# A change to a kernel

A Trainium2 kernel in raw Bass. Each change is traced through the code before it is run; then its result is given, and at the end why.

## The inputs

From the reference program:

~~~python
D_MODEL = 1024
BATCH = 1
SEQ = 512
DEPTH = 2
DEC_BATCH = 8
DEC_SEQ = 8
PAST_LEN = 4096
PAGE_SIZE = 128
D_FF = 2816
EPS = 1e-6
CHUNK = 128
A_GROUPS = 4
A_WIDTH = 512
A_GW = A_WIDTH // A_GROUPS
POOL_WINDOWS = (2, 4, 8, 16)
B_GROUPS = 4
B_WIDTH = 512
B_GW = B_WIDTH // B_GROUPS
POOL_BUF = 15
C_HEADS = 4
C_DQK = 128
C_DV = 256
C_QK_WIDTH = C_HEADS * C_DQK
C_V_WIDTH = C_HEADS * C_DV
MLSTM_CHUNK = 128
N_BRANCH = 3
IN_SPLITS = (A_WIDTH, A_WIDTH, B_WIDTH, C_QK_WIDTH, C_QK_WIDTH, C_V_WIDTH, C_V_WIDTH, C_HEADS, C_HEADS, N_BRANCH * D_MODEL)
IN_COLS = 7688
kernel_name = 'hybrid_gmlp_pool_mlstm_decoder_step'
_drawn_inputs = setup_inputs
def setup_inputs(seed: int = 0) -> dict:
    key = jax.random.key(seed)
    keys = jax.random.split(key, 32)
    ks = [keys[i] for i in range(32)]
    def nrm(shape, scale):
        return jax.random.normal(ks.pop(), shape, jnp.float32) * scale
    def gain(shape):
        return 1.0 + nrm(shape, 0.05)
    inp = {}
    inp['x_prompt'] = nrm((BATCH, SEQ, D_MODEL), 1.0)
    inp['x_sample'] = nrm((DEC_BATCH, DEC_SEQ, D_MODEL), 1.0)
    inp['state_pool'] = nrm((DEPTH, DEC_BATCH, POOL_BUF, B_WIDTH), 1.0)
    inp['state_mlstm_C'] = nrm((DEPTH, DEC_BATCH, C_HEADS, C_DV, C_DQK), 0.1)
    inp['state_mlstm_n'] = nrm((DEPTH, DEC_BATCH, C_HEADS, C_DQK), 0.3)
    inp['state_mlstm_m'] = nrm((DEPTH, DEC_BATCH, C_HEADS), 0.5)
    inp['ffn1_norm_pre'] = gain((DEPTH, D_MODEL))
    inp['ffn1_w_in'] = nrm((DEPTH, D_MODEL, 2 * D_FF), D_MODEL ** -0.5)
    inp['ffn1_w_down'] = nrm((DEPTH, D_FF, D_MODEL), D_FF ** -0.5)
    inp['ffn1_norm_post'] = gain((DEPTH, D_MODEL))
    inp['mix_norm_pre'] = gain((DEPTH, D_MODEL))
    inp['w_in'] = nrm((DEPTH, D_MODEL, IN_COLS), D_MODEL ** -0.5)
    inp['gmlp_ln_g'] = gain((DEPTH, A_WIDTH))
    inp['gmlp_ln_b'] = nrm((DEPTH, A_WIDTH), 0.02)
    inp['gmlp_w_s'] = nrm((DEPTH, A_GROUPS, CHUNK, CHUNK), CHUNK ** -0.5)
    inp['gmlp_b_s'] = 1.0 + nrm((DEPTH, A_GROUPS, CHUNK), 0.1)
    inp['pool_w'] = nrm((DEPTH, B_GROUPS, B_GW, B_GW), B_GW ** -0.5)
    inp['pool_scale'] = gain((DEPTH, B_WIDTH))
    inp['mlstm_i_bias'] = nrm((DEPTH, C_HEADS), 0.1)
    inp['mlstm_f_bias'] = 3.0 + nrm((DEPTH, C_HEADS), 0.5)
    inp['mlstm_norm_g'] = gain((DEPTH, C_V_WIDTH))
    inp['proj_a'] = nrm((DEPTH, A_WIDTH, D_MODEL), A_WIDTH ** -0.5)
    inp['proj_b'] = nrm((DEPTH, B_WIDTH, D_MODEL), B_WIDTH ** -0.5)
    inp['proj_c'] = nrm((DEPTH, C_V_WIDTH, D_MODEL), C_V_WIDTH ** -0.5)
    inp['w_out'] = nrm((DEPTH, D_MODEL, D_MODEL), D_MODEL ** -0.5)
    inp['mix_norm_post'] = gain((DEPTH, D_MODEL))
    inp['ffn2_norm_pre'] = gain((DEPTH, D_MODEL))
    inp['ffn2_w_in'] = nrm((DEPTH, D_MODEL, 2 * D_FF), D_MODEL ** -0.5)
    inp['ffn2_w_down'] = nrm((DEPTH, D_FF, D_MODEL), D_FF ** -0.5)
    inp['ffn2_norm_post'] = gain((DEPTH, D_MODEL))
    return inp
def setup_inputs(seed=0):
    import zlib
    import numpy as np
    out = dict(_drawn_inputs(seed))
    spreads = {}
    factors = {'gmlp_ln_b': 2.896}
    for name, (base, spread) in spreads.items():
        noise = np.random.default_rng([zlib.crc32(name.encode()), seed]).standard_normal(out[name].shape)
        drawn = base * np.exp(spread * noise) if base else spread * noise
        out[name] = jnp.asarray(drawn.astype(out[name].dtype))
    for name, factor in factors.items():
        out[name] = (out[name] * factor).astype(out[name].dtype)
    return out
~~~

## The kernel

This version passes the check below. Parts that the changes do not touch are left out, as marked.

~~~python
from contextlib import ExitStack
import concourse.bass as bass
from concourse import mybir
ALU = mybir.AluOpType
ACT = mybir.ActivationFunctionType
AX = mybir.AxisListType
F32 = mybir.dt.float32
F32R = mybir.dt.float32r
I32 = mybir.dt.int32
P = 128
EPS = 1e-6
NEG = -1e30
POOL_WINDOWS = (2, 4, 8, 16)
def trunk_program(nc, a, o):
    DEPTH, D, TWO_FF = a["ffn1_w_in"].shape
    SEQ = a["x_prompt"].shape[1]
    DB, DS = a["x_sample"].shape[0:2]
    NS = DB * DS
    T = SEQ + NS
    H = T // 2
    DF = TWO_FF // 2
    KD = D // P
    FT = DF // P
    AT = a["gmlp_ln_g"].shape[1] // P
    BT = a["pool_scale"].shape[1] // P
    HEADS, DV, DK = a["state_mlstm_C"].shape[2:5]
    CT_ = HEADS * DV // P
    VH = DV // P
    BUF = a["state_pool"].shape[2]
    NC = SEQ // P
# ... lines 31 to 33 left out
    Z_U, Z_V, Z_B, Z_Q, Z_K, Z_VAL, Z_O = 0, 4, 8, 12, 16, 20, 28
    NZ = 36
    COL_I, COL_F, COL_G = NZ * P, NZ * P + HEADS, NZ * P + 2 * HEADS
    Z_RUNS = [(Z_Q, 16), (Z_V, 4), (Z_U, 4), (Z_B, 4), (Z_O, 8)]
    Z_ORDER = [t0 + i for t0, n in Z_RUNS for i in range(n)]
    HEAD_START = 16
    CHUNK_O = 5
    CHUNK_END = NZ - (8 - CHUNK_O)
    CHUNKS = [min(8, FT - c) for c in range(0, FT, 8)]
    NCH = len(CHUNKS)
    Q_FFN1 = 0
    Q_DOWN1 = Q_FFN1 + FT
    Q_MIX = Q_DOWN1 + KD * NCH // 2
    Q_GATE = Q_MIX + 1 + NZ // 2
# ... lines 48 to 50 left out
    SLOT_USES = Q_DOWN2 + KD * NCH // 2
    PAIRS = 2 * FT + 3 * KD
    G_FFN = (0, FT + 3 * KD)
    G_MIX = FT
    DVE_STEPS = 125
    with ExitStack() as ctx:
# ... lines 57 to 60 left out
        def place(name, shape, dt, at):
            size = 4
            for s in shape[1:]:
                size *= s
            assert base <= at and at + size <= top, (name, at, size, top)
            return nc.alloc_sbuf_tensor_at(name, shape, dt, offset=at)
        TB = 4 * T
# ... lines 68 to 70 left out
        R_AT = RING_AT + 3 * 2 * KD * P * 4
        TAIL_AT = R_AT + NZ * TB
        R_END = R_AT + 2 * 22 * TB
        C_AT = R_END
# ... lines 75 to 85 left out
        a_hi = place("a_hi", [P, AT, T], F32R, R_AT + Z_V * TB)
        a_lo = place("a_lo", [P, AT, T], F32R, TAIL_AT)
        b_hi = place("b_hi", [P, BT, T], F32R, TAIL_AT + AT * TB)
        b_lo = place("b_lo", [P, BT, T], F32R, R_AT + Z_U * TB)
        c_hi = place("c_hi", [P, CT_, T], F32R, R_AT + Z_Q * TB)
        c_lo = place("c_lo", [P, CT_, T], F32R, R_AT + Z_VAL * TB)
        merged_hi = place("merged_hi", [P, KD, T], F32R, R_AT + Z_O * TB)
# ... lines 93 to 97 left out
        cursor = [C_AT]
        def small(name, shape, dt=F32):
            n = 4
            for s in shape[1:]:
                n *= s
            t = place(name, shape, dt, cursor[0])
            cursor[0] += (n + 31) // 32 * 32
            return t
# ... lines 106 to 114 left out
        NGAIN = 6 * KD + BT + CT_
        gains = small("gains", [P, DEPTH * NGAIN])
        gain = small("gain", [P, NGAIN])
# ... lines 118 to 121 left out
        G_POOL, G_HEAD = 6 * KD, 6 * KD + BT
        TMP = cursor[0]
        gate_act = [place(f"gate_act{i}", [P, T], F32, TMP + i * TB) for i in range(2)]
        prod = [place(f"prod{i}", [P, T], F32, TMP + (2 + i) * TB) for i in range(2)]
        sq = [place(f"sq{i}", [P, T], F32, TMP + (4 + i) * TB) for i in range(2)]
# ... lines 127 to 130 left out
        cursor[0] = TMP
# ... lines 132 to 160 left out
        cursor[0] = R_AT + (Z_O + CHUNK_O) * TB
# ... lines 162 to 166 left out
        assert cursor[0] <= TAIL_AT
        cursor[0] = (TAIL_AT + (2 * DB * DK + DB * VE) * 4 + 31) // 32 * 32
        s_vt = small("s_vt", [NS, VE])
        s_kw = small("s_kw", [NS, DK])
        s_den = small("s_den", [NS, 1])
        s_rec = small("s_rec", [NS, 1])
# ... lines 173 to 179 stand in the diff
        ws_s = small("ws_s", [NS, AT, NS])
# ... lines 181 to 188 stand in the diff
        seg = small("seg", [P, WID])
        win_a = small("win_a", [P, WID])
        win_b = small("win_b", [P, WID])
        prev_raw = small("prev_raw", [DB * BUF, BT * P])
# ... lines 193 to 199 stand in the diff
        def halves(t2):
            return t2.rearrange("p (b n) -> p b n", b=2)
        raw = [sem("raw0"), sem("raw1")]
        hi = [sem("hi0"), sem("hi1")]
        lo = [sem("lo0"), sem("lo1")]
        mm = [sem("mm0"), sem("mm1")]
# ... lines 206 to 217 left out
        merge1 = sem("merge1")
# ... lines 219 to 228 left out
        gated = sem("gated")
# ... lines 230 to 236 left out
        z_out = sem("z_out")
# ... lines 238 to 288 left out
        c0_done = [sem("c0_done0"), sem("c0_done1")]
# ... lines 290 to 293 left out
        wsT_s = sem("wsT_s")
# ... lines 295 to 299 left out
        ln_std = sem("ln_std")
        vn_sb = sem("vn_sb")
        vn_done = sem("vn_done")
        mix_ps = sem("mix_ps")
        a_sb = sem("a_sb")
        prev_in = sem("prev_in")
        pw_in = sem("pw_in")
        prev_ps = sem("prev_ps")
        prev_sb = sem("prev_sb")
        prow_ps = sem("prow_ps")
        prow_sb = sem("prow_sb")
        prow_done = sem("prow_done")
# ... lines 312 to 314 left out
        pmix_ps = sem("pmix_ps")
        b_sb = sem("b_sb")
        a_hi_s = sem("a_hi_s")
        a_lo_s = sem("a_lo_s")
        b_hi_s = sem("b_hi_s")
        b_lo_s = sem("b_lo_s")
        o_sig = sem("o_sig")
        c_sb = sem("c_sb")
        c_hi_s = sem("c_hi_s")
        c_lo_s = sem("c_lo_s")
        sig_s = sem("sig_s")
        merged_s = sem("merged_s")
        merged_hi_s = sem("merged_hi_s")
# ... lines 328 to 331 left out
        def cols(w, l, k0, kt, c0_, n=P):
            return w[bass.ds(l, 1), k0 * P:(k0 + kt) * P, bass.ds(c0_, n)].rearrange("a (k p) n -> p (a k) n", p=P)
# ... lines 334 to 336 left out
        def apart(eng):
            eng.sem_inc(passed, 1)
# ... lines 339 to 341 left out
        def _(sp):
            def load(j, q, kt, src, n=P):
                sp.wait_ge(lo[j], q + 1)
                sp.dma_start(w_raw[:, j, 0:kt, 0:n], src).then_inc(raw[j], 16)
# ... lines 346 to 354 left out
            with sp.Fori(0, DEPTH) as l:
                q0 = l * SLOT_USES
                ffn(l, a["ffn1_w_in"], a["ffn1_w_down"], q0 + Q_FFN1)
                load(0, q0 + Q_MIX, KD, cols(a["w_in"], l, 0, KD, COL_I, HEADS), HEADS)
                load(1, q0 + Q_MIX, KD, cols(a["w_in"], l, 0, KD, COL_F, HEADS), HEADS)
                n0_ = 0
                for t0, cnt in Z_RUNS:
                    with sp.Fori(0, cnt // 2) as i:
                        for j in range(2):
                            load(j, q0 + Q_MIX + 1 + n0_ // 2 + i, KD,
# ... lines 365 to 372 stand in the diff
                    for j in range(2):
                        load(j, q0 + Q_OUT + i, KD, cols(a["w_out"], l, 0, KD, i * 2 * P + j * P))
                ffn(l, a["ffn2_w_in"], a["ffn2_w_down"], q0 + Q_FFN2)
        @block.gpsimd
        def _(pool):
# ... lines 378 to 385 left out
            pool.memset(w_hi[:, 0, :, :].bitcast(F32), 0.0).then_inc(mm[0], 1)
            pool.memset(w_hi[:, 1, :, :].bitcast(F32), 0.0).then_inc(mm[1], 1)
# ... lines 388 to 396 left out
            pool.affine_select(out=block01[:, :], in_=block01[:, :], compare_op=ALU.is_ge, fill=0.0, base=0,
                               pattern=[[-DS, DB]], channel_multiplier=1).then_inc(s_const, 1)
            pool.affine_select(out=last01[:, :], in_=last01[:, :], compare_op=ALU.not_equal, fill=1.0,
                               base=1 - DS, pattern=[[-DS, DB]], channel_multiplier=1).then_inc(s_const, 1)
            pool.wait_ge(s_const, 13)
            m3 = mask_s[:, :].rearrange("p (b t) -> p b t", b=DB)
            pool.affine_select(out=m3, in_=m3, compare_op=ALU.is_ge, fill=NEG, base=0,
                               pattern=[[-DS, DB], [0, DS]], channel_multiplier=1).then_inc(s_const, 1)
            pool.affine_select(out=block01[:, :], in_=block01[:, :], compare_op=ALU.is_ge, fill=0.0, base=DS - 1,
                               pattern=[[DS, DB]], channel_multiplier=-1).then_inc(s_const, 1)
            def lo_part(j, q, kt, n=P):
                pool.wait_ge(hi[j], q + 1)
                pool.tensor_tensor(w_lo[:, j, 0:kt, 0:n], w_raw[:, j, 0:kt, 0:n],
                                   w_hi[:, j, 0:kt, 0:n].bitcast(F32), ALU.subtract).then_inc(lo[j], 1)
            def ffn(q0):
# ... lines 412 to 414 left out
                with pool.Fori(0, KD // 2) as i:
                    for n in range(2 * NCH):
                        lo_part(n % 2, q0 + FT + i * NCH + n // 2, CHUNKS[n % NCH])
            with pool.Fori(0, DEPTH) as l:
                q0 = l * SLOT_USES
                ffn(q0 + Q_FFN1)
                lo_part(0, q0 + Q_MIX, KD, HEADS)
                lo_part(1, q0 + Q_MIX, KD, HEADS)
                with pool.Fori(0, NZ // 2) as i:
# ... lines 424 to 432 stand in the diff
                ffn(q0 + Q_FFN2)
        @block.tensor
        def _(pe):
            def transpose(out, in_, n):
                return pe.transpose(out, in_, ident[0:n, 0:n])
            def unit(j, q, kt, n_ps, rhs_hi, rhs_lo, k0=0, first=True, last=True):
                pe.wait_ge(lo[j], q + 2)
                for k in range(kt):
                    for part, (w, r) in enumerate(((w_hi, rhs_hi), (w_hi, rhs_lo), (w_lo, rhs_hi))):
                        for b in range(2):
                            ins = pe.matmul(ps[:, 2 * n_ps + b, 0:H], w[:, j, k, :],
                                            r(k0 + k)[:, b * H:(b + 1) * H],
                                            start=first and k == 0 and part == 0,
                                            stop=last and k == kt - 1 and part == 2)
                ins.then_inc(mm[j], 1)
            def first_units(l, s, q, n_ps):
                for j in range(2):
                    pe.wait_ge(lo[j], q + 2)
                for k in range(KD):
                    pe.wait_ge(h_lo_s, (l * 3 + s) * KD + k + 1)
                    for j in range(2):
# ... lines 454 to 457 left out
                        if k == KD - 1:
                            ins.then_inc(mm[j], 1)
            hh = lambda k: h_hi[:, k, :]
            hl = lambda k: h_lo[:, k, :]
# ... lines 462 to 466 left out
            def pre_norm(l, s):
                nb = l * 3 + s
                for k in range(KD):
                    pe.wait_ge(x_sq, nb * KD + k + 1)
                    sum_rows(3, sq[k % 2][:, :], k == 0, k == KD - 1).then_inc(x_ss, 1)
# ... lines 472 to 511 left out
            with pe.Fori(0, DEPTH) as l:
# ... lines 513 to 518 left out
                def z_tile(n, i=0, pair_=None, left=1):
                    pe.wait_ge(z_out, l * NZ + n + 2 * i + 2 - left)
                    unit(n % 2, q0 + Q_MIX + 1 + n // 2 + i, KD, n % 2 if pair_ is None else pair_, hh, hl)
# ... lines 522 to 531 left out
                for ch in range(NC + 1):
                    t0, n = tokens(ch)
# ... lines 534 to 547 left out
                zn = HEAD_START
                n = P
                for ch in range(NC):
                    h = ch
                    t0 = ch * P
                    cc = l * NC + ch
# ... lines 554 to 643 left out
                    pe.wait_ge(cu_sb, hs * VH + 1)
                    c0_update(1)
                    pe.wait_ge(st_sb, l * NC + ch + 1)
                    pe.wait_ge(hc_sb, cc + 1)
# ... lines 648 to 652 left out
                    pe.wait_ge(cu_sb, (hs + 1) * VH)
# ... lines 654 to 661 left out
                for i in range(HEADS * VH):
                    h, vh = i // VH, i % VH
# ... lines 664 to 671 left out
                for ch in range(NC + 1):
                    t0, n = tokens(ch)
# ... lines 674 to 676 left out
                    for g in range(AT):
                        ins = transpose(ps[0:n, bk, g * P:(g + 1) * P], z[:, Z_V + g, t0:t0 + n], P)
                    ins.then_inc(av_ps, 1)
                pe.wait_ge(wsT_s, l + 1)
                pe.matmul(ps[0:NS, 6, 0:AT * DS], rep8[:, :], wsT[0:DS, :, 0:DS], start=True, stop=True)\
                    .then_inc(wss_ps, 1)
# ... lines 683 to 689 stand in the diff
                    pe.wait_ge(vn_sb, cc + 1)
                    if ch >= 2:
                        pe.wait_ge(a_sb, cc - 1)
                    for g in range(AT):
                        out = ps[:, bk, g * n:(g + 1) * n]
                        if ch < NC:
                            bias, weights = bs_row[0:1, g, :], wsT[:, g, :]
                        else:
                            bias, weights = bs_row[0:1, g:g + 1, 0:DS].broadcast_to([1, DB, DS]), ws_s[:, g, :]
                            out_b = out.rearrange("p (b t) -> p b t", b=DB)
                        pe.matmul(out if ch < NC else out_b, ones[0:1, :], bias, start=g == 0, stop=False,
                                  skip_group_check=True)
# ... lines 702 to 739 stand in the diff
                apart(pe)
                out_tiles(l, 1, q0 + Q_OUT, [KD], lambda k: merged_hi[:, k, :],
                          lambda k: (merged_lo0 if k < KD // 2 else merged_lo1)[:, k % (KD // 2), :])
                post_norm(l, 1)
                pre_norm(l, 2)
# ... lines 745 to 747 left out
            for ch in range(NC + 1):
                t0, n = tokens(ch)
# ... lines 750 to 756 left out
        def _(act):
# ... lines 758 to 765 left out
            def pre_norm(l, s):
                nb = l * 3 + s
                for k in range(KD):
# ... lines 769 to 771 left out
                    act.activation(sq[k % 2][:, :], xT[:, k, :], ACT.Square).then_inc(x_sq, 1)
                root(2 * nb)
                for k in range(KD):
                    act.wait_ge(h_f, nb * KD + k + 1)
                    act.activation(h_hi[:, k, :], prod[k % 2][:, :], ACT.Copy).then_inc(h_hi_s, 1)
            def hi_part(j, q):
                act.wait_ge(raw[j], (q + 1) * 16)
                act.wait_ge(mm[j], q + 1)
                act.activation(w_hi[:, j, :, :], w_raw[:, j, :, :], ACT.Copy).then_inc(hi[j], 1)
# ... lines 781 to 813 left out
            for ch in range(NC + 1):
                t0, n = tokens(ch)
# ... lines 816 to 828 left out
            for ch in range(NC + 1):
                t0, n = tokens(ch)
# ... lines 831 to 839 left out
            with act.Fori(0, DEPTH) as l:
                link = Link(l)
# ... lines 842 to 848 left out
                lsl = bass.ds(l, 1)
# ... lines 850 to 859 left out
                def z_tile(n, t, i=0, pair_=None):
                    hi_part(n % 2, q0 + Q_MIX + 1 + n // 2 + i + 1)
                    dst = z[:, bass.ds(t + 2 * i, 1), :].rearrange("p a (b n) -> p (a b) n", b=2)
                    act.activation(dst, pair(n % 2 if pair_ is None else pair_), ACT.Copy).then_inc(z_out, 1)
# ... lines 864 to 887 left out
                zn = HEAD_START
                for ch in range(NC):
                    h = ch
                    t0, n = ch * P, P
                    cc = l * NC + ch
# ... lines 893 to 940 left out
                    def store_c0(vh):
                        act.wait_ge(cu_sb, hs * VH + vh + 1)
                        dst = o["C_sample"][lsl, :, h, vh * P:(vh + 1) * P, :]
                        act.dma_start(dst.rearrange("a b v k -> v (a b) k"), c0[:, vh, :, :]).then_inc(c0_done[vh], 16)
# ... lines 945 to 948 left out
                    act.wait_ge(hct_ps, cc + 1)
# ... lines 950 to 954 left out
                    act.activation(z[:, Z_VAL + VH * h:Z_VAL + VH * (h + 1), SEQ:T],
                                   ps[:, 2, 0:VH * NS].rearrange("p (c n) -> p c n", c=VH), ACT.Copy).then_inc(s_ht_sb, 1)
                    if h < HEADS - 1:
                        act.wait_ge(c0_done[0], 16 * (hs + 1))
# ... lines 959 to 962 left out
                act.activation(nT_out[:, :], ps[0:HEADS, 6, 0:P], ACT.Copy).then_inc(cT_sb, 1)
# ... lines 964 to 966 left out
                act.dma_start(o["n_prompt"][lsl, 0].rearrange("a h k -> (a h) k"), nT_out[:, :]).then_inc(c_done, 16)
                act.dma_start(o["n_sample"][lsl].rearrange("a b h k -> (a b) (h k)"), n0[:, :]).then_inc(n_done, 16)
                act.wait_ge(n_done, 16 * (l + 1))
                act.dma_start(ws_raw[:, :, :], a["gmlp_w_s"][lsl].rearrange("a g t s -> t (a g) s")).then_inc(a_in, 16)
                act.dma_start(bs_row[:, :, :], a["gmlp_b_s"][lsl]).then_inc(a_in, 16)
                act.dma_start(ln_gb[:, 0, :], a["gmlp_ln_g"][lsl, :].broadcast_to([P, AT * P])).then_inc(a_in, 16)
                act.dma_start(ln_gb[:, 1, :], a["gmlp_ln_b"][lsl, :].broadcast_to([P, AT * P])).then_inc(a_in, 16)
                act.wait_ge(c_done, 32 * (l + 1))
                act.dma_start(prev_raw[:, :], a["state_pool"][lsl].rearrange("a b r c -> (a b r) c")).then_inc(prev_in, 16)
                act.dma_start(o["pool_sample"][lsl, :, 0:BUF - DS, :], a["state_pool"][lsl, :, DS:BUF, :]).then_inc(prow_done, 16)
                for ch in range(NC + 1):
                    t0, n = tokens(ch)
                    bk = (4, 5, 4, 5, 7)[ch]
                    act.wait_ge(av_ps, l * (NC + 1) + ch + 1)
# ... lines 981 to 1004 stand in the diff
                    act.activation(seg[:, BUF:BUF + SEQ], z[:, Z_B + g, 0:SEQ], ACT.Copy)
                    ss = seg[:, BUF + SEQ:WID].rearrange("p (b r) -> p b r", b=DB)
# ... lines 1007 to 1029 stand in the diff
                            act.activation(merged_hi[:, bass.ds(2 * i + m2, 1), :].rearrange("p a n -> p (a n)"),
                                           sq[m2][:, :], ACT.Copy).then_inc(merged_hi_s, 1)
                out_tiles(l, 1, q0 + Q_OUT, 1)
                root(2 * (l * 3 + 1) + 1)
                pre_norm(l, 2)
                ffn(l, 1, q0 + Q_FFN2)
                root(2 * (l * 3 + 2) + 1)
            for ch in range(NC + 1):
                t0, n = tokens(ch)
                act.wait_ge(xo_ps, ch + 1)
                act.activation(x_in[0:n, ch, 0:512], ps[0:n, 2 * (ch % 3), :], ACT.Copy)
                act.activation(x_in[0:n, ch, 512:1024], ps[0:n, 2 * (ch % 3) + 1, :], ACT.Copy).then_inc(xo_sb, 1)
                act.wait_ge(xo_sb, ch + 1)
                dst = o["y_prompt"][0, t0:t0 + n, :] if ch < NC else o["y_sample"].rearrange("b t d -> (b t) d")
                act.dma_start(dst, x_in[0:n, ch, :]).then_inc(xo_done, 16)
# ... lines 1045 to 1048 left out
            act.wait_ge(vn_done, 16 * DEPTH)
            act.wait_ge(prow_done, 48 * DEPTH)
            for vh in range(VH):
                act.wait_ge(c0_done[vh], 16 * HEADS * DEPTH)
        @block.vector
        def _(dve):
# ... lines 1055 to 1063 left out
            def recip_root(n_ps, ri):
                dve.tensor_scalar(halves(rstd[:, :]), pair(n_ps), 1.0 / D, EPS, ALU.mult, ALU.add).then_inc(rs_var, 1)
                dve.wait_ge(rs_sqrt, ri + 1)
                dve.reciprocal(rstd[:, :], rstd[:, :]).then_inc(rs_inv, 1)
# ... lines 1068 to 1129 left out
            with dve.Fori(0, DEPTH) as l:
                link = Link(l)
# ... lines 1132 to 1210 left out
                for ch in range(NC):
                    h = ch
                    t0, n = ch * P, P
                    cc = l * NC + ch
                    hs = l * HEADS + h
                    inter, w_in = tok_exp[:, ch, 0:HEADS], tok_exp[:, ch, 64:64 + HEADS]
# ... lines 1217 to 1239 left out
                    dve.wait_ge(qk_ps, cc + 1)
                    dve.wait_ge(dt_sb, cc + 1)
                    dve.scalar_tensor_tensor(out=wt[:, :, :], in0=ps[:, 4, :].rearrange("p (h t) -> p h t", h=HEADS),
                                             scalar=QK_SCALE, in1=dt_[:, :, :], op0=ALU.mult, op1=ALU.mult).then_inc(wt_sb, 1)
                    link(c0_decay(1))
                    def two_heads(r):
# ... lines 1246 to 1249 left out
                        dve.tensor_tensor(num[:, hr, :], num[:, hr, :], ps[:, 4:6, 0:VE], ALU.add).then_inc(num_sb, 1)
# ... lines 1251 to 1256 left out
                    dve.tensor_tensor(s_num[:, :], s_num[:, :], ps[0:NS, 2, 0:VE], ALU.add).then_inc(s_num_sb, 1)
# ... lines 1258 to 1264 left out
                    def c0_add(vh):
                        dve.wait_ge(cu_ps, hs * VH + vh + 1)
                        cv = c0[:, vh, :, :]
                        dve.tensor_tensor(cv, cv, ps[:, 2:4, :].rearrange("p b (c k) -> p (b c) k", k=DK),
                                          ALU.add).then_inc(cu_sb, 1)
                    c0_add(0)
                    dve.wait_ge(st_ps, l * NC + ch + 1)
                    link(dve.tensor_tensor(state[:, :, :], state[:, :, :],
                                           decay[:, :, ch:ch + 1].broadcast_to([P, HEADS, VE]), ALU.mult))
# ... lines 1274 to 1280 stand in the diff
                                         op0=ALU.is_ge, op1=ALU.mult).then_inc(wsT_s, 1)
                dve.wait_ge(wss_ps, l + 1)
                for g in range(AT):
                    rep = ps[0:NS, 6, g * DS:(g + 1) * DS].unsqueeze(1).broadcast_to([NS, DB, DS])
                    dve.scalar_tensor_tensor(out=ws_s[:, g, :].rearrange("p (b t) -> p b t", b=DB),
                                             in0=mask_s[:, :].rearrange("p (b t) -> p b t", b=DB), scalar=-0.5, in1=rep,
                                             op0=ALU.is_ge, op1=ALU.mult)
                for ch in range(NC + 1):
                    _, n = tokens(ch)
                    dve.wait_ge(av_sb, l * (NC + 1) + ch + 1)
                    link(dve.bn_stats(ln_stats[0:n, ch, :], vn[0:n, ch, :]), True)
# ... lines 1292 to 1317 stand in the diff
                    for j in range(g + 1):
                        dst = bufs[j % 2]
                        first += step
                        link(dve.tensor_tensor(dst[:, first:WID], src[:, first:WID], src[:, first - step:WID - step], ALU.add))
                        src, step = dst, 2 * step
                    if g:
                        dve.wait_ge(pmix_ps, gg)
                    dve.scalar_tensor_tensor(out=pooled[:, 16:SEQ], in0=src[:, BUF + 16:BUF + SEQ], scalar=1.0 / w,
                                             in1=seg[:, BUF + 16:BUF + SEQ], op0=ALU.mult, op1=ALU.subtract)
                    sview = lambda t_: t_[:, BUF + SEQ:WID].rearrange("p (b r) -> p b r", b=DB)[:, :, BUF:BUF + DS]
                    dve.scalar_tensor_tensor(out=pooled[:, SEQ:T].rearrange("p (b t) -> p b t", b=DB), in0=sview(src),
                                             scalar=1.0 / w, in1=sview(seg), op0=ALU.mult, op1=ALU.subtract)
# ... lines 1330 to 1375 stand in the diff
                out_tiles(l, 1)
                post_norm(l, 1)
                pre_norm(l, 2)
                ffn(l, 1)
                post_norm(l, 2)
                assert link.n == DVE_STEPS, link.n
# ... lines 1382 to 1407 left out
~~~

## The check

Each version is built for the chip and then run in the instruction-level simulator with its race detector on. The run must end, and the outputs must be finite and agree with the reference within bounds. A version can fail by a data race, a semaphore race, a deadlock, NaN or inf, wrong values, a read of memory that it has not written, or a refusal by the build. The simulator fills memory that was never written with NaN and refuses most reads of bytes that still belong to an earlier tile.

## Change 1, to the kernel above

~~~diff
--- before.py
+++ after.py
@@ -173,7 +173,7 @@
         s_ss = small("s_ss", [NS, 1])
         s_var = small("s_var", [NS, 1])
         assert cursor[0] <= R_END
-        cursor[0] = TMP
+        cursor[0] = TMP + 2 * TB
         ln_gb = small("ln_gb", [P, 2, AT * P])
         ws_raw = small("ws_raw", [P, AT, P])
         wsT = small("wsT", [P, AT, P])
@@ -181,8 +181,8 @@
         bs_row = small("bs_row", [1, AT, P])
         vn = small("vn", [P, NC + 1, AT * P])
         ln_stats = small("ln_stats", [P, NC + 1, 6])
-        ln_mv = small("ln_mv", [P, NC + 1, 2])
-        ln_rstd = small("ln_rstd", [P, NC + 1])
+        ln_mvr = small("ln_mvr", [P, 3 * (NC + 1)])
+        ln_mv, ln_rstd = ln_mvr[:, 0:2 * (NC + 1)].rearrange("p (c v) -> p c v", v=2), ln_mvr[:, 2 * (NC + 1):]
         pool_rows_p = small("pool_rows_p", [BUF, BT * P])
         WID = BUF + SEQ + DB * (BUF + DS)
         cursor[0] = TAIL_AT
@@ -193,7 +193,7 @@
         prevT = small("prevT", [P, BT, DB * BUF])
         pooled = small("pooled", [P, T])
         pool_rows_s = small("pool_rows_s", [NS, BT * P])
-        pool_w = place("pool_w_sb", [P, BT, P], F32, TMP + 4096)
+        pool_w = place("pool_w_sb", [P, BT, P], F32, TMP + 2 * TB + 4096)
         ps = ctx.enter_context(nc.psum_tensor("ps", [P, 8, 512], F32))
         def pair(n):
             return ps[:, 2 * n:2 * n + 2, 0:H]
@@ -365,8 +365,11 @@
                                  cols(a["w_in"], l, 0, KD, (t0 + j) * P + i * 2 * P))
                     n0_ += cnt
                 with sp.Fori(0, KD) as m:
-                    for br, (w, kt) in enumerate((("proj_a", AT), ("proj_b", BT), ("proj_c", CT_))):
-                        q = q0 + Q_GATE + 3 * m + br
+                    load(0, q0 + Q_GATE + m, KD, cols(a["w_in"], l, 0, KD, COL_G + 2 * D + m * P))
+                    load(1, q0 + Q_GATE + m, CT_, cols(a["proj_c"], l, 0, CT_, m * P))
+                with sp.Fori(0, KD) as m:
+                    for br, (w, kt) in enumerate((("proj_a", AT), ("proj_b", BT))):
+                        q = q0 + Q_GATE + KD + 2 * m + br
                         load(0, q, KD, cols(a["w_in"], l, 0, KD, COL_G + br * D + m * P))
                         load(1, q, kt, cols(a[w], l, 0, kt, m * P))
                 with sp.Fori(0, KD // 2) as i:
@@ -424,9 +427,12 @@
                     for j in range(2):
                         lo_part(j, q0 + Q_MIX + 1 + i, KD)
                 with pool.Fori(0, KD) as m:
-                    for br, kt in enumerate((AT, BT, CT_)):
-                        lo_part(0, q0 + Q_GATE + 3 * m + br, KD)
-                        lo_part(1, q0 + Q_GATE + 3 * m + br, kt)
+                    lo_part(0, q0 + Q_GATE + m, KD)
+                    lo_part(1, q0 + Q_GATE + m, CT_)
+                with pool.Fori(0, KD) as m:
+                    for br, kt in enumerate((AT, BT)):
+                        lo_part(0, q0 + Q_GATE + KD + 2 * m + br, KD)
+                        lo_part(1, q0 + Q_GATE + KD + 2 * m + br, kt)
                 with pool.Fori(0, KD // 2) as i:
                     for j in range(2):
                         lo_part(j, q0 + Q_OUT + i, KD)
@@ -683,7 +689,7 @@
                 while zn < NZ:
                     z_tile(zn)
                     zn += 1
-                for ch in range(NC + 1):
+                def mix_a(ch):
                     t0, n = tokens(ch)
                     cc = l * (NC + 1) + ch
                     bk = 4 + ch % 2
@@ -702,38 +708,61 @@
                         ins = pe.matmul(out, vn[0:n, ch, g * P:(g + 1) * P], weights, start=False,
                                         stop=g == AT - 1, skip_group_check=True)
                     ins.then_inc(mix_ps, 1)
-                pe.wait_ge(prev_in, 16 * (l + 1))
-                apart(pe)
-                NPREV = DB * BUF
-                pe.wait_ge(z_out, l * NZ + NZ + 2)
-                for g in range(BT):
-                    transpose(ps[:, 6, g * NPREV:(g + 1) * NPREV], prev_raw[:, g * P:(g + 1) * P], NPREV)
-                for g in range(BT):
-                    transpose(ps[0:BUF, 7, g * P:(g + 1) * P], z[:, Z_B + g, SEQ - BUF:SEQ], P)
-                for g in range(BT):
-                    ins = transpose(ps[0:NS, 0, g * P:(g + 1) * P], z[:, Z_B + g, SEQ:T], P)
-                ins.then_inc(prow_ps, 1)
-                pe.wait_ge(pw_in, 16 * (l + 1))
-                pe.wait_ge(prow_sb, l + 1)
-                for g in range(BT):
+                def rows_b():
+                    pe.wait_ge(prev_in, 16 * (l + 1))
+                    pe.wait_ge(a_sb, l * (NC + 1) + NC)
+                    apart(pe)
+                    NPREV = DB * BUF
+                    for g in range(BT):
+                        transpose(ps[:, 6, g * NPREV:(g + 1) * NPREV], prev_raw[:, g * P:(g + 1) * P], NPREV)
+                    for g in range(BT):
+                        transpose(ps[0:BUF, 7, g * P:(g + 1) * P], z[:, Z_B + g, SEQ - BUF:SEQ], P)
+                    for g in range(BT):
+                        ins = transpose(ps[0:NS, 5, g * P:(g + 1) * P], z[:, Z_B + g, SEQ:T], P)
+                    ins.then_inc(prow_ps, 1)
+                def mix_b(g):
                     gg = l * BT + g
+                    if g == 0:
+                        pe.wait_ge(pw_in, 16 * (l + 1))
+                        pe.wait_ge(prow_sb, l + 1)
+                    else:
+                        pe.wait_ge(b_sb, gg)
                     pe.wait_ge(pooled_s, gg + 1)
                     for b in range(2):
                         ins = pe.matmul(ps[:, 6 + b, 0:H], pool_w[:, g, :], pooled[:, b * H:(b + 1) * H],
                                         start=True, stop=True)
                     ins.then_inc(pmix_ps, 1)
-                    pe.wait_ge(b_sb, gg + 1)
+                between = {(0, 0): lambda: (mix_a(0), mix_a(1)), (0, 1): lambda: (mix_a(2), mix_a(3)),
+                           (1, 0): lambda: (mix_a(4), rows_b())}
+                for g in range(BT):
+                    between[(2 + g, 0)] = lambda g=g: mix_b(g)
+                for m in range(KD):
+                    q = q0 + Q_GATE + m
+                    if m == 0:
+                        pe.wait_ge(z_out, l * NZ + NZ + 2)
+                    else:
+                        pe.wait_ge(sig_s, l * 3 * KD + m)
+                    unit(0, q, KD, 1, hh, hl)
+                    if (m, 0) in between:
+                        between[(m, 0)]()
+                    if m == 0:
+                        pe.wait_ge(c_lo_s, (l + 1) * CT_)
+                    else:
+                        pe.wait_ge(gated, l * PAIRS + G_MIX + m + 2)
+                    unit(1, q, CT_, 0, lambda k: c_hi[:, k, :], lambda k: c_lo[:, k, :])
+                    if (m, 1) in between:
+                        between[(m, 1)]()
                 pe.wait_ge(a_lo_s, l + 1)
                 pe.wait_ge(b_lo_s, l + 1)
-                pe.wait_ge(c_lo_s, (l + 1) * CT_)
+                pe.wait_ge(gated, l * PAIRS + G_MIX + KD + 2)
                 apart(pe)
-                branches = ((a_hi, a_lo, AT), (b_hi, b_lo, BT), (c_hi, c_lo, CT_))
+                branches = ((a_hi, a_lo, AT), (b_hi, b_lo, BT))
                 with pe.Fori(0, KD // 2) as i:
                     for m2 in range(2):
                         for br, (bh, bl, kt) in enumerate(branches):
-                            n = 3 * m2 + br
-                            pe.wait_ge(gated, l * PAIRS + G_MIX + 6 * i + n + 1)
-                            q = q0 + Q_GATE + 6 * i + n
+                            n = 2 * m2 + br
+                            pe.wait_ge(gated, l * PAIRS + G_MIX + KD + 4 * i + n + 1)
+                            q = q0 + Q_GATE + KD + 4 * i + n
                             unit(0, q, KD, 2 * (n % 2), hh, hl)
                             unit(1, q, kt, 2 * (n % 2) + 1, lambda k: bh[:, k, :], lambda k: bl[:, k, :])
                 pe.wait_ge(merged_lo_s, (l + 1) * KD)
@@ -981,24 +1010,36 @@
                     act.activation(vn[0:n, ch, :], ps[0:n, bk, :], ACT.Gelu_apprx_tanh).then_inc(av_sb, 1)
                 act.activation(z[:, Z_U:Z_U + AT, :], z[:, Z_U:Z_U + AT, :], ACT.Gelu_apprx_tanh).then_inc(u_gelu, 1)
                 act.wait_ge(ln_var, l + 1)
-                act.activation(ln_rstd[:, :], ln_rstd[:, :], ACT.Sqrt).then_inc(ln_std, 1)
+                act.activation(ln_rstd, ln_rstd, ACT.Sqrt).then_inc(ln_std, 1)
+                def sigmoid_o(t0, t1):
+                    act.activation(z[:, Z_O + t0:Z_O + t1, :], z[:, Z_O + t0:Z_O + t1, :], ACT.Sigmoid).then_inc(o_sig, 1)
+                def c_hi_parts(t0, t1):
+                    for t in range(t0, t1):
+                        act.wait_ge(c_sb, l * CT_ + t + 1)
+                        act.activation(c_hi[:, t, :], z[:, Z_O + t, :], ACT.Copy).then_inc(c_hi_s, 1)
+                sigmoid_o(0, CHUNK_O)
+                z_tile(zn, Z_ORDER[zn])
+                zn += 1
+                c_hi_parts(0, CHUNK_O)
+                act.wait_ge(wsT_s, l + 1)
+                act.dma_start(pool_w[:, :, :], a["pool_w"][lsl].rearrange("a g c d -> c (a g) d")).then_inc(pw_in, 16)
                 while zn < NZ:
                     z_tile(zn, Z_ORDER[zn])
                     zn += 1
-                act.wait_ge(vn_sb, (l + 1) * (NC + 1))
-                act.dma_start(o["gmlp_v_sample"][lsl].rearrange("a b t c -> (a b t) c"), vn[0:NS, NC, :]).then_inc(vn_done, 16)
-                act.wait_ge(wsT_s, l + 1)
-                act.dma_start(pool_w[:, :, :], a["pool_w"][lsl].rearrange("a g c d -> c (a g) d")).then_inc(pw_in, 16)
+                act.wait_ge(z_out, (l + 1) * NZ + 2)
+                sigmoid_o(CHUNK_O, CT_)
+                c_hi_parts(CHUNK_O, CT_)
                 NPREV = DB * BUF
-                act.wait_ge(prow_ps, l + 1)
-                act.activation(prevT[:, :, :], ps[:, 6, 0:BT * NPREV].rearrange("p (g r) -> p g r", g=BT), ACT.Copy)
-                act.activation(pool_rows_p[:, :], ps[0:BUF, 7, :], ACT.Copy)
-                act.activation(pool_rows_s[:, :], ps[0:NS, 0, :], ACT.Copy).then_inc(prow_sb, 1)
-                act.wait_ge(prow_sb, l + 1)
-                act.dma_start(o["pool_prompt"][lsl, 0].rearrange("a r c -> (a r) c"), pool_rows_p[:, :]).then_inc(prow_done, 16)
-                act.dma_start(o["pool_sample"][lsl, :, BUF - DS:BUF, :], pool_rows_s[:, :]).then_inc(prow_done, 16)
-                act.activation(z[:, Z_O:Z_O + CT_, :], z[:, Z_O:Z_O + CT_, :], ACT.Sigmoid).then_inc(o_sig, 1)
-                for g in range(BT):
+                def rows_b():
+                    act.wait_ge(prow_ps, l + 1)
+                    act.activation(prevT[:, :, :], ps[:, 6, 0:BT * NPREV].rearrange("p (g r) -> p g r", g=BT), ACT.Copy)
+                    act.activation(pool_rows_p[:, :], ps[0:BUF, 7, :], ACT.Copy)
+                    act.activation(pool_rows_s[:, :], ps[0:NS, 5, :], ACT.Copy).then_inc(prow_sb, 1)
+                    act.wait_ge(prow_sb, l + 1)
+                    act.dma_start(o["pool_prompt"][lsl, 0].rearrange("a r c -> (a r) c"), pool_rows_p[:, :]).then_inc(prow_done, 16)
+                    act.dma_start(o["pool_sample"][lsl, :, BUF - DS:BUF, :], pool_rows_s[:, :]).then_inc(prow_done, 16)
+                    act.dma_start(o["gmlp_v_sample"][lsl].rearrange("a b t c -> (a b t) c"), vn[0:NS, NC, :]).then_inc(vn_done, 16)
+                def seg_b(g):
                     gg = l * BT + g
                     if g:
                         act.wait_ge(pooled_s, gg)
@@ -1007,23 +1048,30 @@
                     act.activation(ss[:, :, 0:BUF], prevT[:, g, :].rearrange("p (b r) -> p b r", b=DB), ACT.Copy)
                     act.activation(ss[:, :, BUF:BUF + DS], z[:, Z_B + g, SEQ:T].rearrange("p (b t) -> p b t", b=DB),
                                    ACT.Copy).then_inc(seg_sb, 1)
-                act.wait_ge(a_sb, (l + 1) * (NC + 1))
-                act.activation(a_hi[:, :, :], z[:, Z_U:Z_U + AT, :], ACT.Copy).then_inc(a_hi_s, 1)
-                act.wait_ge(b_sb, (l + 1) * BT)
-                act.wait_ge(prow_done, 48 * (l + 1))
-                act.activation(b_hi[:, :, :], z[:, Z_B:Z_B + BT, :], ACT.Copy).then_inc(b_hi_s, 1)
-                for t in range(CT_):
-                    act.wait_ge(c_sb, l * CT_ + t + 1)
-                    act.activation(c_hi[:, t, :], z[:, Z_O + t, :], ACT.Copy).then_inc(c_hi_s, 1)
+                for m in range(KD):
+                    hi_part(0, q0 + Q_GATE + m + 1)
+                    act.wait_ge(gated, l * PAIRS + G_MIX + m + 1)
+                    act.activation(halves(gate_act[m % 2][:, :]), pair(1), ACT.Sigmoid).then_inc(sig_s, 1)
+                    if m == 1:
+                        rows_b()
+                    if 1 <= m <= BT:
+                        seg_b(m - 1)
+                    if m == KD - 2:
+                        act.wait_ge(a_sb, (l + 1) * (NC + 1))
+                        act.activation(a_hi[:, :, :], z[:, Z_U:Z_U + AT, :], ACT.Copy).then_inc(a_hi_s, 1)
+                        act.wait_ge(b_sb, (l + 1) * BT)
+                        act.wait_ge(prow_done, 48 * (l + 1))
+                        act.activation(b_hi[:, :, :], z[:, Z_B:Z_B + BT, :], ACT.Copy).then_inc(b_hi_s, 1)
+                    hi_part(1, q0 + Q_GATE + m + 1)
                 act.wait_ge(vn_done, 16 * (l + 1))
                 for half in range(2):
                     with act.Fori(2 * half, 2 * half + 2) as i:
                         for m2 in range(2):
-                            for br in range(3):
-                                n = 3 * m2 + br
+                            for br in range(2):
+                                n = 2 * m2 + br
                                 for j in range(2):
-                                    hi_part(j, q0 + Q_GATE + 6 * i + n + 1)
-                                act.wait_ge(gated, l * PAIRS + G_MIX + 6 * i + n + 1)
+                                    hi_part(j, q0 + Q_GATE + KD + 4 * i + n + 1)
+                                act.wait_ge(gated, l * PAIRS + G_MIX + KD + 4 * i + n + 1)
                                 act.activation(halves(gate_act[n % 2][:, :]), pair(2 * (n % 2)), ACT.Sigmoid)\
                                     .then_inc(sig_s, 1)
                             act.wait_ge(merged_s, l * KD + 2 * i + m2 + 1)
@@ -1274,7 +1322,7 @@
                     dve.tensor_tensor(state[:, :, :], state[:, :, :], ps[:, 4:8, 0:VE], ALU.add).then_inc(st_sb, 1)
                     c0_add(1)
                 dve.wait_ge(ws_ps, l + 1)
-                dve.memset(ln_rstd[:, :], 1.0)
+                dve.memset(ln_rstd, 1.0)
                 m3 = mask_p[:, :].unsqueeze(1).broadcast_to([P, AT, P])
                 dve.scalar_tensor_tensor(out=wsT[:, :, :], in0=m3, scalar=-0.5,
                                          in1=ps[:, 6, :].rearrange("p (g t) -> p g t", g=AT),
@@ -1292,26 +1340,37 @@
                     link(dve.bn_aggr(ln_mv[0:n, ch, :], ln_stats[0:n, ch, :]))
                     ins = dve.tensor_scalar(ln_rstd[0:n, ch:ch + 1], ln_mv[0:n, ch, 1:2], EPS, None, ALU.add)
                 ins.then_inc(ln_var, 1)
+                def branch_c(t0, t1):
+                    for t in range(t0, t1 + 1):
+                        if t < t1:
+                            g = G_HEAD + t
+                            dve.scalar_tensor_tensor(out=z[:, Z_O + t, :], in0=z[:, Z_VAL + t, :], scalar=gain[:, g:g + 1],
+                                                     in1=z[:, Z_O + t, :], op0=ALU.mult, op1=ALU.mult).then_inc(c_sb, 1)
+                        if t > t0:
+                            dve.wait_ge(c_hi_s, l * CT_ + t)
+                            dve.tensor_tensor(c_lo[:, t - 1, :], z[:, Z_O + t - 1, :], c_hi[:, t - 1, :].bitcast(F32),
+                                              ALU.subtract).then_inc(c_lo_s, 1)
+                dve.wait_ge(o_sig, 2 * l + 1)
+                branch_c(0, CHUNK_O)
                 dve.wait_ge(ln_std, l + 1)
-                link(dve.reciprocal(ln_rstd[:, :], ln_rstd[:, :]))
+                link(dve.reciprocal(ln_rstd, ln_rstd))
                 for ch in range(NC + 1):
                     _, n = tokens(ch)
                     v_ = vn[0:n, ch, :]
                     link(dve.tensor_scalar(v_, v_, ln_mv[0:n, ch, 0:1], ln_rstd[0:n, ch:ch + 1], ALU.subtract, ALU.mult))
                     link(dve.tensor_tensor(v_, v_, ln_gb[0:n, 0, :], ALU.mult))
                     dve.tensor_tensor(v_, v_, ln_gb[0:n, 1, :], ALU.add).then_inc(vn_sb, 1)
+                dve.wait_ge(o_sig, 2 * l + 2)
+                branch_c(CHUNK_O, CT_)
                 dve.wait_ge(u_gelu, l + 1)
-                for ch in range(NC + 1):
+                def gate_a(ch):
                     t0, n = tokens(ch)
-                    cc = l * (NC + 1) + ch
-                    dve.wait_ge(mix_ps, cc + 1)
+                    dve.wait_ge(mix_ps, l * (NC + 1) + ch + 1)
                     dst = z[:, Z_U:Z_U + AT, t0:t0 + n]
                     dve.tensor_tensor(dst, dst, ps[:, 4 + ch % 2, 0:AT * n].rearrange("p (g t) -> p g t", g=AT),
                                       ALU.mult).then_inc(a_sb, 1)
-                for vh in range(VH):
-                    dve.wait_ge(c0_done[vh], 16 * HEADS * (l + 1))
-                link(dve.memset(seg[:, 0:BUF], 0.0))
-                for g, w in enumerate(POOL_WINDOWS):
+                def pool_b(g):
+                    w = POOL_WINDOWS[g]
                     gg = l * BT + g
                     dve.wait_ge(seg_sb, gg + 1)
                     src, step, first, bufs = seg, 1, 0, (win_a, win_b)
@@ -1330,46 +1389,58 @@
                     link(dve.tensor_tensor(pooled[:, 0:16], src[:, BUF:BUF + 16], recip16[:, g, :], ALU.mult))
                     ins = dve.tensor_tensor(pooled[:, 0:16], pooled[:, 0:16], seg[:, BUF:BUF + 16], ALU.subtract)
                     ins.then_inc(pooled_s, 1)
-                    dve.wait_ge(pmix_ps, gg + 1)
+                def scale_b(g):
+                    dve.wait_ge(pmix_ps, l * BT + g + 1)
                     dve.tensor_scalar(halves(z[:, Z_B + g, :]), pair(3), gain[:, G_POOL + g:G_POOL + g + 1], None,
                                       ALU.mult).then_inc(b_sb, 1)
-                dve.wait_ge(a_hi_s, l + 1)
-                dve.tensor_tensor(a_lo[:, :, :], z[:, Z_U:Z_U + AT, :], a_hi[:, :, :].bitcast(F32), ALU.subtract).then_inc(a_lo_s, 1)
-                dve.wait_ge(a_lo_s, l + 1)
-                dve.wait_ge(b_hi_s, l + 1)
-                dve.tensor_tensor(b_lo[:, :, :], z[:, Z_B:Z_B + BT, :], b_hi[:, :, :].bitcast(F32), ALU.subtract).then_inc(b_lo_s, 1)
-                dve.wait_ge(o_sig, l + 1)
-                for t in range(CT_ + 1):
-                    if t < CT_:
-                        g = G_HEAD + t
-                        dve.scalar_tensor_tensor(out=z[:, Z_O + t, :], in0=z[:, Z_VAL + t, :], scalar=gain[:, g:g + 1],
-                                                 in1=z[:, Z_O + t, :], op0=ALU.mult, op1=ALU.mult).then_inc(c_sb, 1)
-                    if t:
-                        dve.wait_ge(c_hi_s, l * CT_ + t)
-                        dve.tensor_tensor(c_lo[:, t - 1, :], z[:, Z_O + t - 1, :], c_hi[:, t - 1, :].bitcast(F32),
-                                          ALU.subtract).then_inc(c_lo_s, 1)
+                gate_a(0)
+                gate_a(1)
+                for m in range(KD):
+                    if m == 1:
+                        gate_a(4)
+                        for vh in range(VH):
+                            dve.wait_ge(c0_done[vh], 16 * HEADS * (l + 1))
+                        link(dve.memset(seg[:, 0:BUF], 0.0))
+                        pool_b(0)
+                    if 2 <= m < 2 + BT:
+                        scale_b(m - 2)
+                        if m < 1 + BT:
+                            pool_b(m - 1)
+                    dve.wait_ge(sig_s, l * 3 * KD + m + 1)
+                    dve.wait_ge(mm[1], l * SLOT_USES + Q_GATE + m + 2)
+                    dve.tensor_tensor(halves(z[:, Z_O + m, :]), halves(gate_act[m % 2][:, :]), pair(0), ALU.mult)\
+                        .then_inc(gated, 1)
+                    if m == 0:
+                        gate_a(2)
+                        gate_a(3)
+                    if m == KD - 2:
+                        dve.wait_ge(a_hi_s, l + 1)
+                        dve.tensor_tensor(a_lo[:, :, :], z[:, Z_U:Z_U + AT, :], a_hi[:, :, :].bitcast(F32), ALU.subtract)\
+                            .then_inc(a_lo_s, 1)
+                        dve.wait_ge(a_lo_s, l + 1)
+                        dve.wait_ge(b_hi_s, l + 1)
+                        dve.tensor_tensor(b_lo[:, :, :], z[:, Z_B:Z_B + BT, :], b_hi[:, :, :].bitcast(F32), ALU.subtract)\
+                            .then_inc(b_lo_s, 1)
                 for half, m_lo in enumerate((merged_lo0, merged_lo1)):
                     apart(dve)
                     with dve.Fori(0, 2) as i:
                         for m2 in range(2):
-                            m = 4 * half + m2
-                            for br in range(3):
-                                n = 3 * m2 + br
-                                dve.wait_ge(sig_s, l * 3 * KD + 12 * half + 6 * i + n + 1)
-                                if br == 0:
-                                    dst = sq[m2]
-                                else:
-                                    dst = prod[n % 2]
+                            m = 4 * half + 2 * i + m2
+                            for br in range(2):
+                                n = 2 * m2 + br
+                                dve.wait_ge(sig_s, l * 3 * KD + KD + 8 * half + 4 * i + n + 1)
+                                dst = prod[m2] if br else sq[m2]
                                 dve.tensor_tensor(halves(dst[:, :]), halves(gate_act[n % 2][:, :]), pair(2 * (n % 2) + 1),
                                                   ALU.mult).then_inc(gated, 1)
-                                dve.wait_ge(gated, l * PAIRS + G_MIX + 12 * half + 6 * i + n + 3)
-                                if br == 1:
-                                    dve.tensor_tensor(sq[m2][:, :], sq[m2][:, :], prod[n % 2][:, :], ALU.add).then_inc(merge1, 1)
-                                if br == 2:
-                                    dve.wait_ge(merge1, l * KD + 4 * half + 2 * i + m2 + 1)
-                                    dve.tensor_tensor(sq[m2][:, :], sq[m2][:, :], prod[n % 2][:, :], ALU.add).then_inc(merged_s, 1)
-                            dve.wait_ge(merged_hi_s, l * KD + 4 * half + 2 * i + m2 + 1)
-                            hi_t = merged_hi[:, bass.ds(4 * half + 2 * i + m2, 1), :].bitcast(F32)
+                                dve.wait_ge(gated, l * PAIRS + G_MIX + KD + 8 * half + 4 * i + n + 3)
+                                if br == 0:
+                                    c_m = z[:, bass.ds(Z_O + m, 1), :].rearrange("p a n -> p (a n)")
+                                    dve.tensor_tensor(sq[m2][:, :], sq[m2][:, :], c_m, ALU.add).then_inc(merge1, 1)
+                                else:
+                                    dve.wait_ge(merge1, l * KD + m + 1)
+                                    dve.tensor_tensor(sq[m2][:, :], sq[m2][:, :], prod[m2][:, :], ALU.add).then_inc(merged_s, 1)
+                            dve.wait_ge(merged_hi_s, l * KD + m + 1)
+                            hi_t = merged_hi[:, bass.ds(m, 1), :].bitcast(F32)
                             dve.tensor_tensor(m_lo[:, bass.ds(2 * i + m2, 1), :].rearrange("p a n -> p (a n)"),
                                               sq[m2][:, :], hi_t.rearrange("p a n -> p (a n)"), ALU.subtract)\
                                 .then_inc(merged_lo_s, 1)
~~~

### Trace

1. Hunks in order.
 - Layout: `cursor[0] = TMP + 2 * TB` shifts ln_gb, ws_raw, wsT, ws_s, bs_row, vn, ln_stats and pool_rows_p. `ln_mvr` merges ln_mv and ln_rstd. `pool_w` moves by the same 2·TB.
 - SP and Pool: the gate ring becomes 8 C uses, then 16 A/B uses.
 - PE: `mix_a`, `rows_b` (bank 0 becomes 5) and `mix_b` are interleaved with the C units. Branches drop to two.
 - ACT: sigmoid of O in two parts, c_hi early, gate loop of KD trips with rows_b, seg_b, a_hi and b_hi inside.
 - DVE: branch_c in two parts; gate_a, pool_b, scale_b and the C gating in one loop; the merge adds z[Z_O+m].

2. Layout. T = 576, TB = 2304. The moved smalls take 4096 + 2048 + 2048 + 1024 + 2048 + 10240 + 128 + 64 + 2048 = 23744 bytes and end at TMP + 28352. The merge saves 32 bytes (64 against 64 + 32). `top` and the constants are left out, so the total cannot be formed. pool_w at TMP + 2TB + 4096 is exactly ws_raw (ln_gb is 4096 bytes), and its DMA follows `act.wait_ge(wsT_s, l + 1)`. The reason for the shift is clear: gate_act occupies TMP..TMP+2TB and is now live while vn and pool_w are. prod and sq still overlap ln_gb to vn, and are first written in the second phase.

3. Does the shift make the ln_gb, ws_raw or bs_row DMAs hit something still being read? They now cover 4608..10752 and 13824..15872 from TMP. `n_done` is waited before them and `c_done` after them. The head buffers at TMP (lines 132 to 160) are left out, so this point stays unresolved; nothing printed shows a conflict.

4. AP legality: `ln_mvr[:, 0:10].rearrange(...)` is indexed as `[0:n, ch, :]`, and `ln_rstd[0:n, ch:ch+1]` slices a slice. The kernel already slices rearranged patterns in `sview`. Columns 0..9 and 10..14 are disjoint, and the memset of ln_rstd still fills all 128 rows before the Sqrt.

5. Ring counts. The first phase uses Q_GATE+0..7, the second Q_GATE+8+2m+br up to 23: 24 uses, as before. SP, Pool and PE agree. ACT runs one use ahead: z tiles 34 and 35 convert Q_MIX+19 = Q_GATE; m = 7 converts Q_GATE+8; the last second-phase trip (i=3, n=3) converts Q_GATE+24, the next user's first.

6. `gated` offset. Old and new code both wait `+ n + 3` after op n, so the base is 2. In phase one PE waits m+2 before rewriting pair 0, which means op m−1 has been read. ACT waits m+1 before gate_act[m%2], meaning op m−2 is done. PE waits `sig_s >= m` before rewriting pair 1. DVE reads pair 0 after `mm[1] >= Q_GATE+m+2`, which is unit(1, m) complete given `hi_part`'s same convention. All buffers are covered.

7. Phase change. PE waits `gated ... KD + 2`: op 7 is done, so pairs 0 and 1 are free. Pair 2 was last used by mix_a(4) and rows_b; a_lo_s follows a_sb, and prow_sb was waited by mix_b(0). Pair 3 was last read by scale_b(3), and b_lo_s follows it. The second-phase `sig_s` starts at KD+1, and DVE's index KD+8·half+4i+n+1 ends at 24.

8. Banks inside phase one. mix_a(0) in bank 4 follows `vn_sb`, itself after the Gelu read of av in bank 4. mix_a(4) waits a_sb = 3, so gate_a(2) has left bank 4. rows_b writes bank 5 after `a_sb, l * (NC + 1) + NC` = 4 gates, so gate_a(3) has left it. Bank 6's wss was read before vn_sb, and bank 7's av before av_sb. mix_b(0) waits prow_sb, and later mix_b(g) waits `b_sb, gg`. No two engines meet in a bank.

9. Early C branch. sigmoid_o(0, 5) needs z tiles 28..32. CHUNK_END = 33, and the later ACT `z_tile(zn)` handles the remaining ones; the lines that bring zn there are left out. Their copies are older on ACT than the Gelu that raises av_sb, and ACT then waits ln_var, which DVE raises after av_sb. The Trainium skill's VectorE page warns that same-engine read-after-write needs a semaphore; this chain supplies one. For tiles 33..35 the new `act.wait_ge(z_out, (l + 1) * NZ + 2)` supplies it.

10. c_hi lies on Z_Q/Z_K, c_lo on Z_VAL. c_hi is written after c_sb, and DVE's c_lo[t] after c_hi_s, when z[Z_VAL+t] has already been read. Both follow av_ps, which PE raises after the head loop. o_sig reaches 2l+1 then 2l+2; two increments per layer fit.

11. Start-up cycle? ACT: sigmoid, z_tile(33), c_hi 0..4. DVE: ln_var, o_sig, branch_c, then the reciprocal and vn. PE: z tiles after wss, needing wsT_s, which DVE raised earlier. ACT's z_tile waits only on PE and on SP's weight load. DVE needs c_hi_s, which ACT supplies. No cycle.

12. Loop by hand. m=0: PE unit(0), mix_a(0,1), c_lo_s, unit(1), mix_a(2,3), which need gate_a(0) and gate_a(1), both issued before DVE's m=0. DVE gates 0, then gate_a(2,3). m=1: PE unit(0), mix_a(4), rows_b, then gated 3 (op 0). ACT sigmoid, rows_b, seg_b(0), and only then hi_part(1). DVE gate_a(4), pool_b(0), gate 1. m=2: PE mix_b(0) needs pooled_s = 1, then gated 4 (op 1), which DVE issues after pool_b(0). DVE scale_b(0), then pool_b(1), whose seg_b(1) waits pooled_s = 1. m=5: mix_b(3) needs b_sb = 3 and pool_b(3) from DVE's m=4. m=6: ACT waits b_sb = 4 from DVE's m=5 scale_b(3), then b_hi; PE's unit(1,6) needs only op 5. DVE waits a_hi_s after op 6. m=7 needs hi_part(1) at the end of ACT's m=6, reachable. It runs to the end.

13. TAIL. a_lo covers 0..9216 (seg, win_a, win_b, the start of prev_raw); b_hi covers 9216..18432 (prevT, pooled, pool_rows_s). a_lo follows pooled_s, pmix_ps and scale_b(3). b_hi follows b_sb and `prow_done, 48 * (l + 1)`. b_lo overwrites Z_U after a_lo_s and a_hi_s. Does ACT's first seg write wait for the last c0 store? Its own printed text has prow_ps and, before it, `act.wait_ge(c_done, 32 * (l + 1))`; lines around 945 to 962 and c0's placement are left out.

14. Merge. z[Z_O+m] shares bytes with merged_hi[m]. c_m is added before merge1, then merged_s, then ACT writes merged_hi[m], so the tile is read first. The order a, +c, +b changes only rounding. Each add waits gated or merge1. merged_lo must already avoid merged_hi, hence also the live c tiles.

15. vn's store starts after prow_ps, hence after vn_sb = 5 through mix_a(4). `vn_done` is waited before phase two, whose sig_s holds DVE's prod and sq writes back. Link steps: reciprocal, memset and the pooled chains keep their number, so DVE_STEPS = 125 still holds.

16. Weighing. No certain fault is found. What remains is unseen layout: space at `top` and the shifted DMAs over head buffers. The riskiest new access is the in-place gating into z[Z_O+m], closed by c_hi_s/c_lo_s and by merge1 before merged_hi. The forecast is a pass; next most likely is a race from the shifted layout.

Verdict before the run: it passes the check (chance of passing: 79 in 100).

### Result

The version passed the check.

## Why change 1 passed

A near version failed with a data race:

~~~text
RaceCondition: Single-core race (core 0)
READ(z_59) without proper synchronization with prior op WRITE(z_59) which is Activation instruction #425, but this READ is only synchronized with Activation instructions through #420.
Prior Instruction I-6911 : ACT Activation out=[dt.float32@z_59_set+19584:[[20736, 128], [1, 576]]] in=[dt.float32@ps_set:[[4096, 128], [512, 2], [1, 288]], 0, 1, 0] func=ActivationFunctionType.Copy  update:S[z_out]++1
Current Instruction I-6916 : ACT Activation out=[dt.float32@z_59_set+19008:[[20736, 128], [1, 1728]]] in=[dt.float32@z_59_set+19008:[[20736, 128], [1, 1728]], 0, 1, 0] func=ActivationFunctionType.Sigmoid  update:S[o_sig]++1
~~~

From that version to this one:

~~~diff
--- before.py
+++ after.py
@@ -1027,4 +1027,5 @@
                     z_tile(zn, Z_ORDER[zn])
                     zn += 1
+                act.wait_ge(z_out, (l + 1) * NZ + 2)
                 sigmoid_o(CHUNK_O, CT_)
                 c_hi_parts(CHUNK_O, CT_)
~~~

The place most likely to break is the second sigmoid on ScalarE. `sigmoid_o(CHUNK_O, CT_)` reads `z` tiles 33 to 35, and `z_tile` wrote the last of them just before on the same engine. `act.wait_ge(z_out, (l + 1) * NZ + 2)` makes ScalarE wait until all 36 copies of the layer have counted.

The near version differs by that one line. Its message names a Copy at offset 19584, which is 34 × 576 (tile 34), and a Sigmoid at 19008, 1728 long, which is tiles 33, 34 and 35. The Copy is Activation #425, and the read was ordered only through #420. `hi_part` waits on `raw` and `mm`, not on `z_out`.

The rule comes from the message: program order on ScalarE does not order a read after a write. The VectorE page of the Trainium skill measures the same hazard, including for a ScalarE accumulator output.

In the kernel before the change, the sigmoid over all of `Z_O` followed `act.wait_ge(prow_ps, l + 1)`. TensorE raised that after `pe.wait_ge(z_out, l * NZ + NZ + 2)`, so the protection was indirect. The change moves the sigmoid ahead of that wait.

The first part, tiles 28 to 32, is ordered through `av_sb` and `ln_var`.

On a chip. No chip run of this version is shown, and a pass in the simulator leaves that open.

The trace in hindsight. The forecast was right. Step 9 decided it: it named the new `z_out` wait as what orders tiles 33..35, though step 16 ranked another access as riskiest.

Step 2 is false in "prod and sq still overlap ln_gb to vn". They end at TMP + 13824, where `bs_row` starts; `vn` starts at TMP + 15872, so they cover `ln_gb`, `ws_raw`, `wsT` and `ws_s`.

The pass settles the space under `top` and, for the simulator only, the shifted DMAs of step 3 and the `c0` store against the `seg` write of step 13. Those rested on left-out lines. So did the place of `merged_lo` in step 14, which the trace inferred, and the value of `zn` in step 9.

To carry over. When an operation is moved ahead of a wait on another engine's signal, check whether that wait was also what ordered it after earlier writes by its own engine, and whether a direct wait on the producer's semaphore replaces it.
